# A change to a kernel

A Trainium2 kernel in Tile. Each change is traced through the code before it is run; then its result is given, and at the end why.

## The inputs

From the reference program:

~~~python
D_MODEL = 1024
BATCH = 1
SEQ = 256
DEPTH = 1
SSM_GROUP = 16
SSM_STATE = 64
SSM_WIDTH = D_MODEL // 2
SSM_GROUPS = SSM_WIDTH // SSM_GROUP
HEAD_DIM = 64
N_HEADS = D_MODEL // HEAD_DIM
N_KV = N_HEADS // 4
HPG = N_HEADS // N_KV
ATTN_WIDTH = N_HEADS * HEAD_DIM
KV_WIDTH = N_KV * HEAD_DIM
CMP_BLOCK = 32
CMP_STRIDE = 16
CMP_HIDDEN = 4 * HEAD_DIM
SLC_BLOCK = 64
SLC_TOPK = 16
WINDOW = 512
Q_CHUNK = 64
FORCED_SCORE = 1e4
IN_WIDTH = ATTN_WIDTH + 6 * KV_WIDTH + 3 * N_HEADS + SSM_WIDTH + 2 * D_MODEL
N_GROUPS = 4
EXP_PER_GROUP = 8
N_EXPERTS = N_GROUPS * EXP_PER_GROUP
TOPK_IN_GROUP = 2
D_EXPERT = D_MODEL // 4
MOE_BLOCK = 128
EPS = 1e-6
NEG = -1e30
kernel_name = "hybrid_s5_nsa_hmoe_adaln"
~~~

The reference program's inputs, by name, type and shape:

~~~text
x: float32 [1, 256, 1024]
c: float32 [1, 1024]
ada_w: float32 [1, 1024, 6144]
ada_b: float32 [1, 6144]
norm1_g: float32 [1, 1024]
w_in: float32 [1, 1024, 5168]
ssm_lam_re: float32 [1, 32, 64]
ssm_lam_im: float32 [1, 32, 64]
ssm_log_dt: float32 [1, 32]
ssm_b_re: float32 [1, 32, 64, 16]
ssm_b_im: float32 [1, 32, 64, 16]
ssm_c_re: float32 [1, 32, 16, 64]
ssm_c_im: float32 [1, 32, 16, 64]
ssm_d: float32 [1, 32, 16]
ssm_w_glu: float32 [1, 512, 512]
ssm_w_o: float32 [1, 512, 1024]
nsa_cmp_pos: float32 [1, 2, 32, 64]
nsa_cmp_w1: float32 [1, 2, 2048, 256]
nsa_cmp_w2: float32 [1, 2, 256, 64]
nsa_w_o: float32 [1, 1024, 1024]
w_out: float32 [1, 1024, 1024]
norm2_g: float32 [1, 1024]
moe_w_group: float32 [1, 1024, 4]
moe_b_group: float32 [1, 4]
moe_w_expert: float32 [1, 1024, 32]
moe_b_expert: float32 [1, 32]
moe_w_gate: float32 [1, 32, 1024, 256]
moe_w_up: float32 [1, 32, 1024, 256]
moe_w_down: float32 [1, 32, 256, 1024]
final_g: float32 [1024]
~~~

## The kernel

This version passes the check below. Parts that the changes do not touch are left out, as marked.

~~~python
import math
from contextlib import ExitStack, nullcontext
import concourse.bass as bass
import concourse.tile as tile
from concourse import mybir
from concourse.bass import ds
from concourse._compat import with_exitstack
F32 = mybir.dt.float32
F32R = mybir.dt.float32r
BF16 = mybir.dt.bfloat16
AF = mybir.ActivationFunctionType
ALU = mybir.AluOpType
AX = mybir.AxisListType
PSUM = bass.MemoryType.PSUM
# ... lines 15 to 23 left out
NW = 4
QUADS = [(e, 4, 32) for e in range(NW, NE, 4)]
BLOCKS = QUADS[:2] + [(0, 2, 64)] + QUADS[2:3] + [(2, 2, 64)] + QUADS[3:]
# ... lines 27 to 41 left out
WIN = ["ks", "kw", "vs", "vw", "q0", "q1", "q2", "q3",
       "ga0", "gs0", "ga1", "gs1", "ga2", "gs2", "ga3", "gs3"]
@with_exitstack
def hybrid(ctx: ExitStack, tc: tile.TileContext, A, out, dbg=None, stop=None):
    nc = tc.nc
    V, S, G, T = nc.vector, nc.scalar, nc.gpsimd, nc.tensor
# ... lines 48 to 53 left out
    ringA = ctx.enter_context(tc.tile_pool(name="ringA", bufs=NA))
# ... lines 55 to 59 left out
    def room(name, e, shape, pool=None):
# ... lines 61 to 65 left out
        for s_ in shape:
            n *= s_
# ... lines 68 to 72 left out
        def tile(self, shape, dt, name, tag):
            return proj.tile(shape, dt, name=name, tag=self.tag_)
    def load(src, shape, name, pool=None):
        v = room(name, "", shape, pool)
        nc.sync.dma_start(v, src)
        return v
    prs = ctx.enter_context(ExitStack())
    proj = prs.enter_context(tc.tile_pool(name="proj", bufs=1))
# ... lines 81 to 93 left out
    for b in range(2):
        nc.sync.dma_start(x[:, b], A["x"][b])
        if b == 0:
            nc.sync.dma_start(pk[:, 0:NPK0], A["pk"][:, 0:NPK0])
    pkb = pp.tile([128, 1024], F32, name="pkb")
    win = {}
    def load_win(nm):
        if nm not in win:
            win[nm] = load(A["win"][WIN.index(nm)], [8, 256], f"win_{nm}")
    ada1, slab = [], []
    set_rings([Late("whi"), Late("wlo")] + [ringA] * NA)
    for k in range(8):
        ada1.append(load(A["adat"][k], [8, 256], f"ada1_{k}"))
        if k == 1:
            nc.sync.dma_start(pkb, A["pk"][:, NPK1:NPK])
        if k == 6:
            nc.sync.dma_start(pk[:, NPK0:NPK1], A["pk"][:, NPK0:NPK1])
        if k % 2 == 0:
            two = room("slab", k, [2, 1024])
        nc.sync.dma_start(two[:, k % 2], A["w4"][k])
        slab.append(two[:, k % 2])
    rb = cp.tile([1, 36], F32, name="rb")
    nc.sync.dma_start(rb, A["rb"])
# ... lines 117 to 150 left out
    V.tensor_scalar(maskc1, cend, tq, NEG, op0=ALU.is_gt, op1=ALU.mult)
    V.memset(maskc1[:, 15:16], NEG)
    rowv = cp.tile([128, 1], F32, name="rowv")
    V.tensor_scalar(rowv, tq, 31.0, None, op0=ALU.is_ge)
# ... lines 155 to 165 left out
    for b in range(2):
        V.tensor_scalar(tok1[:, b], tq.to_broadcast([128, 2]), 128.0 * b + 1.0, None, op0=ALU.add)
    def rsqrt1(o, last, part, pool, nm):
# ... lines 169 to 171 left out
        V.tensor_scalar(v_, last, part, 1.0 / D, op0=ALU.add, op1=ALU.mult)
        V.tensor_scalar(h_, last, part, -0.5 / D, op0=ALU.add, op1=ALU.mult)
        V.tensor_scalar(o.bitcast(I32), v_.bitcast(I32), -0.5, 1597463007.0, op0=ALU.mult, op1=ALU.add)
        for _ in range(3):
# ... lines 176 to 181 left out
    V.tensor_scalar(ct, ct, 0.5, 0.5, op0=ALU.mult, op1=ALU.add)
    V.tensor_mul(ct, ct, P("c"))
    V.tensor_copy(csb, ct.unsqueeze(2).to_broadcast([128, 8, 32]))
# ... lines 185 to 200 left out
    def mod_sum(slot, vec, k, tag):
        pm_k = bank(f"pm{vec}{k}", tag)
        for j in range(2):
            for t in range(4):
                T.matmul(pm_k[32 * t:32 * t + 32, 0:256], lhsT=csb[:, 2 * t + j], rhs=slot[:, 2 * t + j], start=j == 0, stop=j == 1, tile_position=(0, 32 * t))
# ... lines 206 to 215 left out
    hTh = proj.tile([128, 8, 256], F32R, name="hTh", tag="hTh")
    hTl = proj.tile([128, 8, 256], F32R, name="hTl", tag="hTl")
    whi = proj.tile([128, 2, 1024], F32R, name="whi", tag="whi")
# ... lines 219 to 225 left out
    def split(src, nm, npart=2):
# ... lines 227 to 240 left out
        T.matmul(o, lhsT=ah, rhs=bh, start=start, stop=False)
        T.matmul(o, lhsT=ah, rhs=bl, start=False, stop=False)
        pe_last[0] = T.matmul(o, lhsT=al, rhs=bh, start=False, stop=stop)
    ADA = {"vc": 8, "ks": 9, "kw": 10, "vs": 11, "vw": 12, "ng": 13, "gs1": 14, "gs3": 15,
           "q0": 16, "gs0": 17, "q1": 18, "ga0": 19, "q2": 20, "ga1": 21, "q3": 22, "ga2": 23}
    SUM = {"ga0": 16, "q2": 17, "ga1": 18, "gs2": 19, "ga2": 20, "ga3": 21, "nwo1": 22, "nwo3": 23}
    def tick(nm):
        while mod_due:
            with tc.issue_after(pe_last[0].ins):
                mod_end(*mod_due.pop(0))
        if nm in ADA:
            with tc.issue_after((pool_last if ADA[nm] > 15 else pe_last)[0].ins):
                ada_next(ADA[nm])
        if nm in SUM:
# ... lines 255 to 257 left out
    def proj_T(nm):
# ... lines 259 to 261 left out
        for k in range(8):
            for m in range(2):
                c = slice(128 * m, 128 * m + 128)
                mm3(o[:, m], w[k][0][:, c], w[k][1][:, c], hTh[:, k], hTl[:, k], k + m == 0, k + m == 8)
        tick(nm if nm != "q0" else "")
        return o
    def proj_N(nm):
# ... lines 269 to 271 left out
        for k in range(8):
            for b in range(2):
                sl = slice(128 * b, 128 * b + 128)
# ... lines 275 to 281 left out
    def ada_next(sl):
        if sl < 16:
            p_ = mod_sum(load(A["adat"][sl], [8, 256], f"ada_{sl}"), 2, sl - 8, "s")
            if early[0]:
                mod_due.append(p_)
# ... lines 287 to 290 left out
        for h in range(2):
            w = adt[:, h]
            G.dma_start(w, A["adat"][sl][:, 4 * h:4 * h + 4])
# ... lines 294 to 301 left out
    def ada_sum(sl):
        with tc.issue_after(pe_last[0].ins):
# ... lines 304 to 312 left out
    def rows(p_):
# ... lines 314 to 316 left out
        hfs.append(hf)
# ... lines 318 to 322 left out
    for k in range(8):
        if k < 6:
            pms.append(mod_sum(ada1[k + 2], 0, k + 2, "s"))
# ... lines 326 to 360 left out
        V.tensor_scalar(ebits, n_, 127.0, 8388608.0, op0=ALU.add, op1=ALU.mult)
        V.tensor_scalar(r_, q_, -1.0, 1.0, op0=ALU.mult, op1=ALU.add)
        V.reciprocal(r_, r_)
        V.scalar_tensor_tensor(r_, q_, 1.0, r_, op0=ALU.add, op1=ALU.mult)
# ... lines 365 to 376 left out
    V.tensor_scalar(q_, r_, 0.25, None, op0=ALU.mult)
# ... lines 378 to 383 left out
        V.scalar_tensor_tensor(sn, sn, a_, sh_, op0=ALU.add, op1=ALU.mult)
        V.scalar_tensor_tensor(cs_, cs_, b_, sh_, op0=ALU.add, op1=ALU.mult)
    V.scalar_tensor_tensor(sn, sn, 1.0, q_, op0=ALU.add, op1=ALU.mult)
    V.scalar_tensor_tensor(cs_, cs_, -0.5, sh_, op0=ALU.add, op1=ALU.mult)
    V.tensor_scalar(cs_, cs_, 1.0, None, op0=ALU.add)
    for _ in range(2):
        V.tensor_mul(q_, sn, sn)
        V.scalar_tensor_tensor(sn, sn, 2.0, cs_, op0=ALU.mult, op1=ALU.mult)
# ... lines 392 to 425 left out
    def bc(a):
        return a.unsqueeze(2).to_broadcast([128, 16, 16])
# ... lines 428 to 439 left out
    for hv in range(2):
        ps_, cs = slice(64 * hv, 64 * hv + 64), slice(16 * hv, 16 * hv + 16)
        for r in range(2):
            S.copy(B0[ps_, :, r, cs], cur[r][ps_])
    for j in range(4):
# ... lines 445 to 448 left out
        for hv in range(2):
            ps_ = slice(64 * hv, 64 * hv + 64)
# ... lines 451 to 453 left out
    for gq in range(8):
        pst = bank(f"pst{gq}", "pt").rearrange("p (a b) -> p a b", a=4)
        for i in range(4):
            T.transpose(pst[:, i], bw[:, 2 * gq + i // 2, i % 2], ident)
        S.copy(Wt[:, 2 * gq:2 * gq + 2].rearrange("p a b c -> p (a b) c"), pst)
    pwt = pp.tile([128, 2, 4, 2, 16], F32, name="pwt")
    def times(o, a, b):
        n = b.shape[1]
        p1, p2 = pwt[:, 0, 0:n], pwt[:, 1, 0:n]
        for p_, r in ((p1, 0), (p2, 1)):
            V.tensor_tensor(p_, a[:, r].unsqueeze(1).unsqueeze(2).to_broadcast([128, n, 2, 16]), b, op=ALU.mult)
# ... lines 465 to 467 left out
    later.enter_context(tc.issue_after(rows_last[0].ins))
# ... lines 469 to 481 left out
    for i_ in range(3):
# ... lines 483 to 485 left out
        V.tensor_copy(aS[:, i_, 0], sq[:, 0:1].to_broadcast([128, 2, 16]))
# ... lines 487 to 503 left out
    for j in range(5):
# ... lines 505 to 508 left out
        for hv in range(2):
            ps_ = slice(64 * hv, 64 * hv + 64)
# ... lines 511 to 514 left out
    G.tensor_mul(skip, ident[0:32, 0:32].unsqueeze(1).to_broadcast([32, 16, 32]), P("dskip")[0:32].unsqueeze(2).to_broadcast([32, 16, 32]))
    G.memset(Tt, 0.0)
    pst = bank("pst2", "pt").rearrange("p (a b) -> p a b", a=4)
    for gi in range(4):
        for r in range(3):
            for q in range(4):
                gp = 4 * gi + q
                if r < 2:
                    T.matmul(pst[32 * q:32 * q + 32, gi], lhsT=B0[:, gp, r], rhs=Vc[:, gp, r, 0:128], start=r == 0, stop=False, tile_position=(0, 32 * q))
                else:
                    T.matmul(pst[32 * q:32 * q + 32, gi, 0:32], lhsT=ident[0:32, 0:32], rhs=skip[:, gp], start=False, stop=True, tile_position=(0, 32 * q))
    cws = [load(A["cw1"][n], [8, 256], f"cw1_{n}") for n in range(2)]
    prep.close()
    adar = ctx.enter_context(tc.tile_pool(name="adar", bufs=1))
    adt = adar.tile([128, 2048], F32, name="adt", tag="w").rearrange("p (h t n) -> p h t n", h=2, t=4)
    ringE = ctx.enter_context(tc.tile_pool(name="ringE", bufs=NE_))
# ... lines 531 to 539 left out
    def sc8(a):
        return a.unsqueeze(3).to_broadcast([128, 2, 16, 8])
    sctv = [sp.tile([128, 2, 16, 8], F32, name=f"sctv{i}") for i in range(2)]
    def scan():
        for k in range(1, 8):
            for gh in range(2):
                e, sa, sb, g_ = (G, sct, sct2, slice(0, 10)) if gh == 0 else (V, *sctv, slice(10, 16))
# ... lines 547 to 557 left out
        for i_, d in enumerate((1, 2, 4)):
# ... lines 559 to 561 left out
            G.tensor_mul(ra, aS[:, i_, 0].unsqueeze(3).to_broadcast([128, 2, 16, n_]), R[:, 0:2, :, 1:1 + n_])
            G.tensor_mul(rb_, aS[:, i_, 1].unsqueeze(3).to_broadcast([128, 2, 16, n_]), R[:, 1:3, :, 1:1 + n_])
# ... lines 564 to 575 left out
    at = ap_.enter_context(tc.tile_pool(name="at", bufs=1))
# ... lines 577 to 582 left out
    for i, nm in enumerate(("kc", "vc")):
# ... lines 584 to 597 left out
    with tc.issue_after(kv_last.ins):
# ... lines 599 to 603 left out
        V.tensor_scalar(tmp, tmp, 0.044715, 1.0, op0=ALU.mult, op1=ALU.add)
        V.tensor_mul(tmp, tmp, ps_)
        S.activation(tmp2, tmp, AF.Tanh, scale=GELU_C)
        V.scalar_tensor_tensor(o, tmp2, 1.0, ps_, op0=ALU.add, op1=ALU.mult)
# ... lines 608 to 611 left out
    def keys(nm, offs):
        o = proj_T(nm)
        for gp in range(2):
            own = slice(64 * gp, 64 * gp + 64)
            for b in range(2):
                src = o[own, :, 128 * b:128 * b + 128]
                for hv in range(2):
                    hs = slice(64 * hv, 64 * hv + 64)
                    dst = KS[hs].rearrange("p (m two) t -> p m two t", two=2)[:, :, gp, offs[b]:offs[b] + 128]
                    S.copy(dst, src)
                V.tensor_sub(KL[own].rearrange("p (m two) t -> p m two t", two=2)[:, :, gp, offs[b]:offs[b] + 128], src,
                             f32(KS[own].rearrange("p (m two) t -> p m two t", two=2)[:, :, gp, offs[b]:offs[b] + 128]))
    keys("ks", (128, 0))
    pc = psb.tile([128, 512], F32, name="pc", tag="pt", bufs=2)
    for n in range(4):
        if n > 1:
            cws.append(load(A["cw1"][n], [8, 256], f"cw1_{n}"))
# ... lines 629 to 631 left out
        for kd in range(2):
# ... lines 633 to 636 left out
            else:
                V.tensor_tensor(blk[:, kd, :, :, 0:15], k8[:, 4 * (n % 2):4 * (n % 2) + 4, :, n // 2:n // 2 + 15],
                                P("pos")[:, 4 * n:4 * n + 4].unsqueeze(2).unsqueeze(3).to_broadcast([128, 4, 4, 15]), op=ALU.add)
        for c in range(4):
            for kd in range(2):
                T.matmul(pc[64 * kd:64 * kd + 64, 0:256], lhsT=blk[:, kd, c].rearrange("p g n -> p (g n)"), rhs=cw[:, 4 * kd + c],
                         start=n + c == 0, stop=n + c == 6, tile_position=(0, 64 * kd))
# ... lines 644 to 659 left out
    for g in range(4):
        gs = slice(64 * (g % 2), 64 * (g % 2) + 64)
# ... lines 662 to 683 left out
    for i, nm in enumerate(("vs", "vw")):
        o = proj_N(nm)
        S.copy(vv[:, i], o)
    wng = load(A["wng"], [8, 48], "wng")
# ... lines 688 to 698 left out
    V.tensor_scalar(gt, gt, 0.5, 0.5, op0=ALU.mult, op1=ALU.add)
# ... lines 700 to 707 left out
    def outputs(o, hb, tl):
        for jj in range(4):
            for m in range(3):
                for q in range(4):
# ... lines 712 to 717 left out
                    y_last[0] = T.matmul(dst, lhsT=lw, rhs=rw, start=m == 0, stop=m == 2, tile_position=(0, 32 * q))
# ... lines 719 to 722 left out
        of = o.rearrange("p m t -> p (m t)")
# ... lines 724 to 728 left out
    with tc.issue_after(y_last[0].ins):
        q0 = proj_T("q0")
# ... lines 731 to 735 left out
    for i, vec in enumerate((2, 5)):
        nc.sync.dma_start(gb[i], A["ada_b"][:, 1024 * vec:1024 * vec + 1024].to_broadcast([128, 1024]))
# ... lines 738 to 743 left out
    def glu():
        wg_ = load(A["glu"], [4, 512], "glu")
        zs = []
        for mh in range(2):
            wg = split(wg_[:, :, 256 * mh:256 * mh + 256], f"glu{mh}", 1)
            zs.append(mmtile(f"z{mh}").rearrange("p (m t) -> p m t", m=2))
            for k in range(4):
                for m in range(2):
                    c = slice(128 * m, 128 * m + 128)
                    mm3(zs[mh][:, m], wg[k][0][:, c], wg[k][1][:, c], yTh[:, k], yTl[:, k], k + m == 0, k + m == 4)
        for mh in range(2):
# ... lines 755 to 757 left out
            S.activation(za, flat(zs[mh]), AF.Tanh, scale=0.5)
# ... lines 759 to 767 left out
    def ssm_out(n):
        gate(f"gs{n}")
        t = tg[f"gs{n}"]
        w = split(load(A["wso"][n], [4, 256], f"wso{n}"), f"wso{n}", 1)
        o = mmtile(f"p2_{n}").rearrange("p (m t) -> p m t", m=2)
        for k in range(4):
            for m in range(2):
                c = slice(128 * m, 128 * m + 128)
                mm3(o[:, m], w[k][0][:, c], w[k][1][:, c], yTh[:, k], yTl[:, k], k + m == 0, k + m == 4)
        V.scalar_tensor_tensor(t, t, 1.0, flat(o), op0=ALU.add, op1=ALU.mult)
    FILL = ((lambda: ssm_out(0),), (lambda: gate("ga0"), lambda: ssm_out(1)), (lambda: gate("ga1"), lambda: ssm_out(2)),
            (lambda: gate("ga2"), lambda: gate("ga3"), lambda: ssm_out(3)))
    for qc in range(4):
        G2_, ip = qc // 2, qc % 2
        o = proj_T(f"q{qc}") if qc else q0
        QS = aw.tile([128, 2, 2, 256], F32R, name=f"QS{qc}", tag="QS", bufs=2)
        for gp in range(2):
            own, oth = slice(64 * gp, 64 * gp + 64), slice(64 - 64 * gp, 128 - 64 * gp)
            S.copy(QS[own, :, gp], o[own])
            V.tensor_sub(QS[oth, :, gp], o[own], f32(QS[own, :, gp]))
        if qc == 0:
            tick("q0")
# ... lines 790 to 793 left out
        for ii in range(2):
            for gp in range(2):
                g = 2 * G2_ + gp
                h = 4 * g + 2 * ip + ii
                own = slice(64 * gp, 64 * gp + 64)
# ... lines 799 to 802 left out
                def score(s_, t0, c0, n, masks):
                    T.matmul(s_[:, 0:n], lhsT=QS[:, ii, gp, t0:t0 + 128], rhs=KS[:, g, c0:c0 + n], start=True, stop=False)
                    T.matmul(s_[:, 0:n], lhsT=QS[:, ii, gp, t0:t0 + 128], rhs=KL[:, g, c0:c0 + n], start=False, stop=False)
                    for z, (a_, b_, m_) in enumerate(masks):
                        T.matmul(s_[:, a_:b_], lhsT=identb, rhs=m_, start=False, stop=z == len(masks) - 1)
# ... lines 808 to 839 left out
            for z, (kd, kb, c0, q0) in enumerate(((0, 0, 0, 0), (1, 0, 256, 0), (0, 1, 512, 128), (1, 1, 640, 128))):
                for gp in (1, 0):
                    g = 2 * G2_ + gp
                    with nullcontext() if gp else tc.issue_after(pv.ins):
                        pv = T.matmul(po[64 * gp:64 * gp + 64, ii, q0:256], lhsT=vv[:, kd, kb, 64 * g:64 * g + 64], rhs=pTs[gp][:, c0:c0 + 256 - q0],
                                      start=z + ii == 0, stop=False, tile_position=(0, 64 * gp))
        cst = aw.tile([128, 2, 4], F32, name=f"cst{qc}", tag="cst", bufs=2)
        cst2 = aw.tile([128, 2, 4], F32, name=f"cst2{qc}", tag="cst2", bufs=2)
        V.tensor_reduce(cst, SC, axis=AX.X, op=ALU.max)
        V.tensor_tensor(SC, SC, cst.unsqueeze(3).to_broadcast([128, 2, 4, 16]), op=ALU.subtract)
        S.activation(SC, SC, AF.Exp, scale=0.125)
        V.tensor_reduce(cst, SC, axis=AX.X, op=ALU.add)
# ... lines 852 to 856 left out
        V.tensor_tensor(SC, SC, cst2.unsqueeze(3).to_broadcast([128, 2, 4, 16]), op=ALU.mult)
# ... lines 858 to 862 left out
        for ii in range(2):
            for gp in range(2):
                T.matmul(po[64 * gp:64 * gp + 64, ii], lhsT=vcz[:, G2_, 2 * ii + gp], rhs=pTc, start=False, stop=ii == 1, tile_position=(0, 64 * gp))
# ... lines 866 to 869 left out
    nwo = [load(A["nwo"][m], [8, 256], f"nwo{m}") for m in range(3)]
# ... lines 871 to 876 left out
    ringD = ctx.enter_context(tc.tile_pool(name="ringD", bufs=ND))
    nwo.append(load(A["nwo"][3], [8, 256], "nwo3", ringD))
    wout = [load(A["wout"][n], [8, 256], f"wout{n}", ringD if n < 2 else None) for n in range(4)]
# ... lines 880 to 882 left out
    g1b, g2b = gb
    wr = P("wr").rearrange("p (k e) -> p k e", k=8)
    wrs = mp.tile([128, 8, 36], F32, name="wrs")
    V.tensor_tensor(wrs, wr, G2.unsqueeze(2).to_broadcast([128, 8, 36]), op=ALU.mult)
    mgh = mg.tile([128, 8, 256], F32R, name="mgh")
    mgl = mg.tile([128, 8, 256], F32R, name="mgl")
    for m4 in range(4):
# ... lines 890 to 892 left out
        for k in range(8):
            for m in range(2):
                c = slice(128 * m, 128 * m + 128)
                mm3(o1[:, m], w1s[k][0][:, c], w1s[k][1][:, c], oTh[:, k], oTl[:, k], k + m == 0, k + m == 8)
        tick(f"nwo{m4}")
        V.scalar_tensor_tensor(ta, ta, 1.0, flat(o1), op0=ALU.add, op1=ALU.mult)
# ... lines 899 to 912 left out
    ringF = ctx.enter_context(tc.tile_pool(name="ringF", bufs=NF, side="right"))
    pbs.close()
    pm_ = ctx.enter_context(tc.tile_pool(name="pm_", bufs=1, space=PSUM))
# ... lines 916 to 918 left out
    def x2_T(n, b, xT):
        px = pm_.tile([128, 2, 128], F32, name=f"px{n}{b}", tag=f"acc{n % 2}{b}")
# ... lines 921 to 923 left out
        pl_due.append((n, b, xT))
# ... lines 925 to 927 left out
    for n in range(4):
        wo = split(wout[n], f"wout{n}")
        cs = slice(256 * n, 256 * n + 256)
        tmp = mg.tile([128, 2, 256], F32, name=f"x2t{n}", tag="x2t", bufs=1)
        xT = mg.tile([128, 2, 256], F32, name=f"xT{n}", tag="xT", bufs=2)
        for b in range(2):
            sl = slice(128 * b, 128 * b + 128)
# ... lines 935 to 937 left out
            with tc.issue_after(pe_last[0].ins):
                if pl_due:
                    x2_logits(*pl_due.pop(0))
                if px_due:
                    x2_T(*px_due.pop(0))
# ... lines 943 to 945 left out
            px_due.append((n, b, xT))
    x2_T(*px_due.pop(0))
    while pl_due:
        x2_logits(*pl_due.pop(0))
    acc = [[pm_.tile([128, 512], F32, name=f"acc{b}{h}", tag=f"acc{b}{h}") for h in range(2)] for b in range(2)]
    with tc.issue_after(pe_last[0].ins):
        for h in range(2):
            for b in range(2):
                T.matmul(acc[b][h], lhsT=perm, rhs=x[:, b, 512 * h:512 * h + 512], start=True, stop=False)
    dbg("x2", x)
    if stop == "x2":
        return
    rq = ctx.enter_context(ExitStack())
    rp = rq.enter_context(tc.tile_pool(name="rp", bufs=1, side="right"))
    mo = cp
    low8 = wr.rearrange("p k e -> p (k e)")[:, 0:64].rearrange("p (i j) -> p i j", i=8)
    V.tensor_tensor(low8, desc.unsqueeze(1).to_broadcast([128, 8, 8]), desc.unsqueeze(2).to_broadcast([128, 8, 8]), op=ALU.is_gt)
    rstd2 = rp.tile([128, 2], F32, name="rstd2")
    part = rp.tile([128, 2], F32, name="part")
    V.tensor_reduce(part, ss2[:, :, 0:3], axis=AX.X, op=ALU.add)
    V.tensor_scalar(part, part, D * EPS, None, op0=ALU.add)
    for b in range(2):
        rsqrt1(rstd2[:, b:b + 1], ss2[:, b, 3:4], part[:, b:b + 1], rp, f"r2{b}")
    lg = rp.tile([128, 2, 36], F32, name="lg")
    for b in range(2):
        V.scalar_tensor_tensor(lg[:, b], plg[:, b], rstd2[:, b:b + 1], rbias, op0=ALU.mult, op1=ALU.add)
    pas.close()
    pmr = ctx.enter_context(tc.tile_pool(name="pmr", bufs=1, space=PSUM, side="right"))
    for h in range(2):
        for b in range(2):
            f_ = slice(512 * h, 512 * h + 512)
            S.activation(x[:, b, f_], x[:, b, f_], AF.Copy, scale=rstd2[:, b:b + 1])
    def rt_(name, shape):
        return rp.tile([128, 2] + shape, F32, name=name)
    def bc3(a_, n):
        return a_.unsqueeze(2).to_broadcast([128, 2, n])
    def rank(vals, n, nm):
        cmp_ = csb.rearrange("p a b -> p (a b)")[:, 0:4 * n * n].rearrange("p (b i z j) -> p b i z j", b=2, i=n, z=2)
        r_ = rt_("rank" + nm, [n])
        one, oth = vals.unsqueeze(3).to_broadcast([128, 2, n, n]), vals.unsqueeze(2).to_broadcast([128, 2, n, n])
        V.tensor_tensor(cmp_[:, :, :, 1], one, oth, op=ALU.is_equal)
        V.tensor_tensor(cmp_[:, :, :, 0], one, oth, op=ALU.is_lt)
        V.tensor_tensor(cmp_[:, :, :, 1], cmp_[:, :, :, 1], low8[:, 0:n, 0:n].unsqueeze(1).to_broadcast([128, 2, n, n]), op=ALU.mult)
        V.tensor_reduce(r_, cmp_.rearrange("p b i z j -> p b i (z j)"), axis=AX.X, op=ALU.add)
        return r_
    gl = lg[:, :, 0:4]
    grank, goh, em, el = rank(gl, 4, "g"), rt_("goh", [4]), rt_("em", [4, 8]), rt_("el", [8])
    V.tensor_scalar(goh, grank, 0.5, None, op0=ALU.is_lt)
    gob = goh.unsqueeze(3).to_broadcast([128, 2, 4, 8])
    V.tensor_tensor(em, lg[:, :, 4:36].rearrange("p b (g e) -> p b g e", g=4), gob, op=ALU.mult)
    V.tensor_reduce(el, em.rearrange("p b g e -> p b e g"), axis=AX.X, op=ALU.add)
    erank, sel, msel = rank(el, 8, "e"), rt_("sel", [8]), rt_("msel", [32])
    V.tensor_scalar(sel, erank, 1.5, None, op0=ALU.is_lt)
    rw = mo.tile([128, 2, 2, 32], F32, name="rw")
    rk1, wsel = rw[:, 0], rw[:, 1]
    mselb = rp.tile([128, 2, 32], BF16, name="mselb")
    for m_ in (mselb, msel):
        V.tensor_tensor(m_.rearrange("p b (g e) -> p b g e", g=4), sel.unsqueeze(2).to_broadcast([128, 2, 4, 8]), gob, op=ALU.mult)
    prk = pmr.tile([128, 512], F32, name="prk", tag="dn1")[:, 0:96].rearrange("p (a e) -> p a e", a=3)
    T.matmul(prk[:, 0], lhsT=ltri, rhs=mselb[:, 0], start=True, stop=False)
    T.matmul(prk[:, 1], lhsT=ltri, rhs=mselb[:, 1], start=False, stop=False)
    T.matmul(prk[:, 1], lhsT=onesb, rhs=mselb[:, 0], start=False, stop=False)
    T.matmul(prk[:, 2], lhsT=onesb, rhs=mselb[:, 0], start=False, stop=False)
    T.matmul(prk[:, 2], lhsT=onesb, rhs=mselb[:, 1], start=False, stop=True)
    V.scalar_tensor_tensor(rk1[:, :, 0:NW], prk[:, 0:2, 0:NW], 1.0, msel[:, :, 0:NW], op0=ALU.add, op1=ALU.mult)
    V.scalar_tensor_tensor(rk1[:, :, NW:NE], prk[:, 0:2, NW:NE], CAP - 31.0, msel[:, :, NW:NE], op0=ALU.add, op1=ALU.mult)
    room_ = proj.tile([128, 2048], F32, name="room_", tag="wlo")
    xe = room_[:, 0:1024].rearrange("p (k s) -> p k s", k=8)
    O2 = room_[:, 1024:1536].rearrange("p (h b s) -> p h b s", h=2, b=2)
    OT2 = room_[:, 1536:2048].rearrange("p (h d) -> p h d", h=2)
    ty2 = g1b.rearrange("p (h d) -> p h d", h=2)
    count, due, dve_last, dve_half, act_last = [0], [], [None], [None], [None]
    def masks(i):
        e0, n, s_ = BLOCKS[i]
        O4 = O2[:, i % 2].rearrange("p b (e s) -> p b e s", e=n)
        for b in range(2):
            V.tensor_tensor(O4[:, b], rk1[:, b, e0:e0 + n].unsqueeze(2).to_broadcast([128, n, s_]), itok1[:, CAP - s_:CAP].unsqueeze(1).to_broadcast([128, n, s_]), op=ALU.is_equal)
        return O2[:, i % 2]
    own = mo.tile([128, 3, 4], F32, name="own")
    V.memset(own, 0.0)
# ... lines 1026 to 1032 stand in the diff
    t2 = pk[:, 0:512].rearrange("p (h d) -> p h d", h=2)
# ... lines 1034 to 1043 stand in the diff
                S.activation(xe[:, k, 0:S_], pg[:, k % 2, 0:S_], AF.Identity, bias=sh2[:, k:k + 1], scale=G2[:, k:k + 1])
            else:
# ... lines 1046 to 1051 stand in the diff
            T.matmul(pm, lhsT=O[:, b, 0:M], rhs=mt[:, b], start=b == 0, stop=b == 1)
        ws = mw.tile([128, 2], F32, name=f"ws{nm}", tag="ws", bufs=4)
        wt = mw.tile([128, 4], F32, name=f"wt{nm}", tag="wt")
        V.tensor_mul(wt[0:M], pm[:, 0:4], mine[0:M])
# ... lines 1056 to 1100 stand in the diff
                    zs = slice(256 * z, 256 * z + 256) if last else slice(0, 512)
                    for b in range(2):
# ... lines 1103 to 1111 stand in the diff
        V.tensor_reduce(gm, gl, axis=AX.X, op=ALU.max)
        V.tensor_tensor(gtmp, gl, bc3(gm, 4), op=ALU.subtract)
        S.activation(gtmp, gtmp, AF.Exp)
        V.tensor_scalar(o1, erank, 0.5, None, op0=ALU.is_lt)
        V.tensor_sub(o2, sel, o1)
        V.tensor_reduce(m1, el, axis=AX.X, op=ALU.max)
        V.tensor_tensor(etmp, o2, el, op=ALU.mult)
        V.tensor_reduce(m2, etmp, axis=AX.X, op=ALU.add)
        V.tensor_sub(m2, m2, m1)
        S.activation(m2, m2, AF.Exp)
        V.tensor_reduce(gsum, gtmp, axis=AX.X, op=ALU.add)
        V.reciprocal(gsum, gsum)
        V.tensor_scalar(m1, m2, 1.0, None, op0=ALU.add)
        V.reciprocal(m1, m1)
        V.tensor_mul(m1, m1, gsum)
        V.tensor_mul(m2, m2, m1)
        V.tensor_tensor(o1, o1, bc3(m1, 8), op=ALU.mult)
        V.tensor_tensor(o2, o2, bc3(m2, 8), op=ALU.mult)
        V.tensor_add(o1, o1, o2)
        V.tensor_tensor(wsel.rearrange("p b (g e) -> p b g e", g=4), o1.unsqueeze(2).to_broadcast([128, 2, 4, 8]), gob, op=ALU.mult)
        meta = mo.tile([128, 2, 8, 5], F32, name="meta")
        V.tensor_copy(meta[:, :, :, 0:4], wsel.rearrange("p b (q e) -> p b q e", e=4))
        V.tensor_copy(meta[:, :, :, 4], tok1[:, :, 0:1].to_broadcast([128, 2, 8]))
        dbg("rk1", rk1)
        dbg("wsel", wsel)
        cnt = mo.tile([128, 32], I32, name="cnt")
        last_ = rp.tile([128, 32], F32, name="last_")
        V.tensor_copy(last_[:, 0:NW], prk[:, 2, 0:NW])
        V.tensor_scalar(last_[:, NW:NE], prk[:, 2, NW:NE], CAP - 32.0, None, op0=ALU.add)
        V.tensor_copy(cnt, last_)
        cmx = mo.tile([128, 1], I32, name="cmx")
        V.tensor_reduce(cmx, last_, axis=AX.X, op=ALU.max)
# ... lines 1144 to 1174 stand in the diff
    rstd3 = mo.tile([128, 2], F32, name="rstd3")
    part3 = mo.tile([128, 2], F32, name="part3")
    def squares():
        for h in range(2):
            for b in range(2):
                S.activation(room_[:, 512 * b:512 * b + 512], acc[b][h], AF.Square, accum_out=ss3[:, b, h:h + 1])
            if h == 0:
                V.tensor_scalar(part3, ss3[:, :, 0], D * EPS, None, op0=ALU.add)
    with tc.issue_after(act_last[0].ins):
        squares()
    cmax = nc.values_load(cmx[0:1, 0:1], min_val=0, max_val=256 + CAP - 32)
    with tc.If(cmax > CAP):
        with tc.For_i(0, NE) as e:
            ce = nc.values_load(cnt[0:1, ds(e, 1)], min_val=0, max_val=256 + CAP - 32)
            for blk_ in range(1, 256 // CAP + 1):
                with tc.If(ce > CAP * blk_):
                    nm = f"g{blk_}"
                    gu_ = [load(A["egu"][ds(e, 1), :, 4 * h:4 * h + 4].rearrange("o p k n -> p (o k) n"), [4, 512], f"gu{nm}{h}") for h in range(2)]
                    dn_ = load(A["edn"][ds(e, 1)].rearrange("o p k n -> p (o k) n"), [2, 1024], f"ed{nm}")
                    rc = mw.tile([128, 2, 2, 1], F32, name=f"rc{nm}", tag="rc")
                    V.tensor_copy(rc, rw[:, :, :, ds(e, 1)])
                    V.tensor_scalar(rc[:, 0], rc[:, 0], -float(CAP * blk_), None, op0=ALU.add)
                    gm_ = mw.tile([128, 2, 5], F32, name=f"gm{nm}", tag="gm")
                    V.tensor_copy(gm_[:, :, 0:1], rc[:, 1])
                    for z in (1, 3):
# ... lines 1200 to 1211 stand in the diff
    ov = out[0].rearrange("(b p) d -> b p d", b=2)
    for b, c0, n in ((0, 0, 512), (0, 512, 512), (1, 0, 512), (1, 512, 512)):
        c, a_ = slice(c0, c0 + n), acc[b][c0 // 512][:, c0 % 512:c0 % 512 + n]
        if (b, c0) == (1, 0):
            S.activation(x[:, b, c], a_, AF.Copy, scale=rstd3[:, b:b + 1])
            G.tensor_mul(x[:, b, c], x[:, b, c], fg[:, c])
        else:
            V.scalar_tensor_tensor(x[:, b, c], a_, rstd3[:, b:b + 1], fg[:, c], op0=ALU.mult, op1=ALU.mult)
        nc.sync.dma_start(ov[b][:, c], x[:, b, c])
    return
def _lay(i):
    import numpy as np
    def kp(a):
        return a.reshape(-1, 128).T
    pk = {}
    pk["c"] = kp(i["c"][0])
    pk["ada_b"] = kp(i["ada_b"][0])[:, [*range(16), *range(24, 40), *range(16, 24), *range(40, 48)]]
    pk["n1g"] = kp(i["norm1_g"][0])
    pk["n2g"] = kp(i["norm2_g"][0])
    pk["lam_re"] = kp(i["ssm_lam_re"][0].reshape(-1))
    pk["lam_im"] = kp(i["ssm_lam_im"][0].reshape(-1))
    pk["log_dt"] = kp(np.repeat(i["ssm_log_dt"][0], 64))
    for n in ("re", "im"):
        pk["b_" + n] = i["ssm_b_" + n][0].reshape(16, 128, 16).transpose(1, 0, 2).reshape(128, 256)
        pk["c_" + n] = i["ssm_c_" + n][0].transpose(0, 2, 1).reshape(16, 128, 16).transpose(1, 0, 2).reshape(128, 256)
    pk["dskip"] = np.tile(i["ssm_d"][0].reshape(16, 32).T, (4, 1))
    pk["pos"] = kp(i["nsa_cmp_pos"][0].reshape(-1))
    w2 = i["nsa_cmp_w2"][0].reshape(2, 2, 128, 64).transpose(0, 2, 1, 3)
    pk["w2k"] = np.concatenate([w2[0], w2[0]], axis=-1).reshape(128, 256)
    pk["w2v"] = w2[1].reshape(128, 128)
    pk["wr"] = np.concatenate([i["moe_w_group"][0], i["moe_w_expert"][0]], axis=1).reshape(8, 128, 36).transpose(1, 0, 2).reshape(128, 288)
    o = {"pk": np.concatenate([pk[n] for n in _PK], axis=1)}
    w = i["w_in"][0]
    qc = [w[:, (8 * g + 4 * gp + ii) * 64:(8 * g + 4 * gp + ii) * 64 + 64] for g in range(2) for ii in range(4) for gp in range(2)]
    q = np.concatenate(qc, axis=1)
    cols = {"u0": w[:, 2608:2864], "u1": w[:, 2864:3120]}
    for n, nm in enumerate(("kc", "vc", "ks", "vs", "kw", "vw")):
        cols[nm] = w[:, 1024 + 256 * n:1280 + 256 * n]
    for n in range(4):
        cols[f"q{n}"] = q[:, 256 * n:256 * n + 256]
        cols[f"ga{n}"] = w[:, 3120 + 256 * n:3376 + 256 * n]
        cols[f"gs{n}"] = w[:, 4144 + 256 * n:4400 + 256 * n]
    o["w4"] = np.stack([cols[n].reshape(8, 128, 256) for n in WIN4]).transpose(1, 2, 0, 3).reshape(8, 128, 1024)
    o["win"] = np.stack([cols[n].reshape(8, 128, 256).transpose(1, 0, 2) for n in WIN])
    o["wng"] = w[:, 2560:2608].reshape(8, 128, 48).transpose(1, 0, 2)
    o["cw1"] = i["nsa_cmp_w1"][0].reshape(2, 4, 4, 128, 256).transpose(1, 3, 0, 2, 4).reshape(4, 128, 8, 256)
    o["glu"] = i["ssm_w_glu"][0].reshape(4, 128, 512).transpose(1, 0, 2)
    o["wso"] = i["ssm_w_o"][0].reshape(4, 128, 4, 256).transpose(2, 1, 0, 3)
    nw = i["nsa_w_o"][0].reshape(2, 2, 4, 64, 4, 256)
    o["nwo"] = nw.transpose(4, 1, 3, 0, 2, 5).reshape(4, 128, 8, 256)
    o["wout"] = i["w_out"][0].reshape(8, 128, 4, 256).transpose(2, 1, 0, 3)
    gu = np.concatenate([i["moe_w_gate"][0].reshape(32, 8, 128, 256), i["moe_w_up"][0].reshape(32, 8, 128, 256)], axis=-1)
    o["egu"] = gu.transpose(0, 2, 1, 3)
    o["edn"] = i["moe_w_down"][0].reshape(32, 2, 128, 1024).transpose(0, 2, 1, 3)
    n = (NE - NW) // 4
    o["egq"] = gu[NW:].reshape(n, 4, 8, 128, 512).transpose(0, 2, 3, 1, 4)
    o["edq"] = i["moe_w_down"][0][NW:].reshape(n, 4, 2, 128, 4, 256).transpose(0, 4, 3, 1, 2, 5).reshape(n, 4, 128, 8, 256)
    o["rb"] = np.concatenate([i["moe_b_group"][0], i["moe_b_expert"][0]])[None]
    aw = i["ada_w"][0].reshape(8, 128, 6, 8, 128)
    two = [aw[:, :, (v, v + 1)][:, :, :, k].reshape(8, 128, 256) for v in (0, 3) for k in range(8)]
    one = [aw[:, :, v, 2 * n:2 * n + 2].reshape(8, 128, 256) for v in (2, 5) for n in range(4)]
    o["adat"] = np.stack([a.transpose(1, 0, 2) for a in two + one])
    o["x"] = i["x"][0].reshape(2, 32, 4, 1024).transpose(0, 2, 1, 3).reshape(2, 128, 1024)
    o["ada_b"] = i["ada_b"]
    o["fg"] = i["final_g"][None]
    return {n: np.ascontiguousarray(a) for n, a in o.items()}
def kernel(**inputs):
    import numpy as _np
    import concourse.bacc as _bacc
    import concourse.tile as _tile
    from concourse import mybir as _mybir
    from concourse.bass_utils import run_bass_kernel_spmd as _run
    nc = _bacc.Bacc("TRN2", target_bir_lowering=False, num_devices=1)
    arrays, A = {}, {}
    for name, a in _lay({n: _np.asarray(v) for n, v in inputs.items()}).items():
        arrays[f"in_{name}_dram"] = a
        A[name] = nc.dram_tensor(f"in_{name}_dram", a.shape, _mybir.dt.from_np(a.dtype), kind="ExternalInput").ap()
    out = nc.dram_tensor("out_0_dram", (1, L, D), F32, kind="ExternalOutput").ap()
    with _tile.TileContext(nc, schedule_with_timeline_sim=True) as tc:
        hybrid(tc, A, out)
    r = _run(nc, [arrays], core_ids=[0])
    return r.results[0]["out_0_dram"]
~~~

## The check

Each version is built for the chip and then run in the instruction-level simulator with its race detector on. The run must end, and the outputs must be finite and agree with the reference within bounds. A version can fail by a data race, a semaphore race, a deadlock, NaN or inf, wrong values, a read of memory that it has not written, or a refusal by the build. The simulator fills memory that was never written with NaN and refuses most reads of bytes that still belong to an earlier tile. Tile gives a tile its slot at its first write; tiles of one tag take their slots in the order in which the code first writes them, while other ready work may be reordered; a deadlock over slots is found when the kernel is built.

## Change 1, to the kernel above

~~~diff
--- before.py
+++ after.py
@@ -1026,7 +1026,7 @@
     for e in range(4):
         V.memset(own[64 * (e % 2):64 * (e % 2) + 64, e // 2, e:e + 1], 1.0)
         V.memset(own[32 * e:32 * e + 32, 2, e:e + 1], 1.0)
-    O_ = masks(0)
+    O_ = [masks(0)]
     mgs.close()
     mx = ctx.enter_context(ExitStack())
     mw = mx.enter_context(tc.tile_pool(name="mw", bufs=2))
@@ -1034,10 +1034,10 @@
     ringG = mx.enter_context(tc.tile_pool(name="ringG", bufs=NG))
     rest = rings[turn[0] % 6:] + rings[:turn[0] % 6]
     set_rings([adar, Late("hTh"), Late("hTl")] + rest[:4] + [ringD] + [ringF] * NF + [ringD] * 2 + rest[4:] + [Late("whi")] + [ringG] * NG)
-    def gather(O, S_, nm):
+    def gather(O, S_, nm, second="gu"):
         for k in range(8):
             if k % 2 == 0:
-                pg = pmr.tile([128, 512], F32, name=f"pg{nm}{k}", tag=("pg", "gu")[k // 2 % 2])[:, 0:256].rearrange("p (k s) -> p k s", k=2)
+                pg = pmr.tile([128, 512], F32, name=f"pg{nm}{k}", tag=("pg", second)[k // 2 % 2])[:, 0:256].rearrange("p (k s) -> p k s", k=2)
             for b in range(2):
                 T.matmul(pg[:, k % 2, 0:S_], lhsT=x[:, b, 128 * k:128 * k + 128], rhs=O[:, b, 0:S_], start=b == 0, stop=b == 1)
             if k % 2:
@@ -1046,6 +1046,8 @@
                 dve_last[0] = V.tensor_scalar(xe[:, k, 0:S_], pg[:, k % 2, 0:S_], G2[:, k:k + 1], sh2[:, k:k + 1], op0=ALU.mult, op1=ALU.add)
             if k == 3:
                 dve_half[0] = dve_last[0]
+            if k % 2:
+                yield
     def slots(M, O, mt, mine, nm):
         pm = pmr.tile([128, 512], F32, name=f"pmeta{nm}", tag="pg")[0:M, 0:5]
         for b in range(2):
@@ -1056,45 +1058,52 @@
         V.tensor_reduce(ws[0:M, 0:1], wt[0:M], axis=AX.X, op=ALU.add)
         V.tensor_copy(ws[0:M, 1:2], pm[:, 4:5])
         return ws
-    def ffn_block(n_e, s_, ws, wgu, wdn, nm, last, then=None):
+    def ffn_block(n_e, s_, ws, wgu, wdn, nm, last, pieces=None, then=None):
         M = s_ * n_e
         gu = pmr.tile([128, 512], F32, name=f"gu{nm}", tag="gu")
         for k in range(8):
-            if last and due and k == 4:
-                due.pop()()
+            if pieces and k in (0, 2, 4):
+                for _ in range(2 if k == 0 else 1):
+                    next(pieces)
             for e in range(n_e):
                 r = slice(s_ * e, s_ * e + s_)
                 gl_ = T.matmul(gu[r], lhsT=xe[:, k, r], rhs=wgu(e, k), start=k == 0, stop=k == 7, tile_position=(0, s_ * e))
-        if due:
-            with tc.issue_after(gl_.ins):
-                due.pop()()
+        ws = ws()
         OT = OT2[:, count[0] % 2]
         V.tensor_scalar(OT[0:M], itok1[0:M], ws[0:M, 1:2], None, op0=ALU.is_equal)
         t = t2[:, count[0] % 2]
         count[0] += 1
+        back = None
+        if due:
+            with tc.issue_after(gl_.ins):
+                back = due.pop()()
         S.activation(t[0:M], gu[0:M, 0:256], AF.Tanh, scale=0.5)
         V.scalar_tensor_tensor(t[0:M], t[0:M], 1.0, gu[0:M, 0:256], op0=ALU.add, op1=ALU.mult)
         V.tensor_tensor(t[0:M], t[0:M], gu[0:M, 256:512], op=ALU.mult)
         if then:
             then()
+        if back:
+            back()
         pa_ = pmr.tile([128, 512], F32, name=f"pa{nm}", tag="dn1")[:, 0:256].rearrange("p (c t) -> p c t", c=2)
         for c in range(2):
             T.transpose(pa_[:, c, 0:M], t[0:M, 128 * c:128 * c + 128], ident[0:M, 0:M])
         ac = mw.tile([128, 2, 128], F32, name=f"ac{nm}", tag="ac")
         S.activation(ac[:, :, 0:M], pa_[:, :, 0:M], AF.Copy, scale=0.5)
         nz = 2 if n_e == 4 else 1
-        for h in range(2):
-            dn = (pmr if h else pm_).tile([128, 512], F32, name=f"dn{nm}{h}", tag=f"dn{h}")
-            ty = ty2[:, h]
-            for z in range(nz):
-                zs = slice(512 // nz * z, 512 // nz * (z + 1))
-                for c in range(2):
-                    for e in range(n_e):
-                        r = slice(s_ * e, s_ * e + s_)
-                        T.matmul(dn[r, zs], lhsT=ac[:, c, r], rhs=wdn(e, c, nz * h + z), start=c == 0, stop=c == 1, tile_position=(0, s_ * e))
-                if last or z == nz - 1:
-                    zs = zs if last else slice(0, 512)
-                    act_last[0] = V.scalar_tensor_tensor(ty[0:M, zs], dn[0:M, zs], ws[0:M, 0:1], g2b[0:M, 512 * h + zs.start:512 * h + zs.stop], op0=ALU.mult, op1=ALU.mult)
+        def down():
+            for h in range(2):
+                dn = (pmr if h else pm_).tile([128, 512], F32, name=f"dn{nm}{h}", tag=f"dn{h}")
+                ty = ty2[:, h]
+                for z in range(nz):
+                    zs = slice(512 // nz * z, 512 // nz * (z + 1))
+                    for c in range(2):
+                        for e in range(n_e):
+                            r = slice(s_ * e, s_ * e + s_)
+                            T.matmul(dn[r, zs], lhsT=ac[:, c, r], rhs=wdn(e, c, nz * h + z), start=c == 0, stop=c == 1, tile_position=(0, s_ * e))
+                    if last or z == nz - 1:
+                        zs = zs if last else slice(0, 512)
+                        act_last[0] = V.scalar_tensor_tensor(ty[0:M, zs], dn[0:M, zs], ws[0:M, 0:1], g2b[0:M, 512 * h + zs.start:512 * h + zs.stop], op0=ALU.mult, op1=ALU.mult)
+            return sums
         def sums():
             for h in range(2):
                 for z in range(2 if last else 1):
@@ -1103,9 +1112,9 @@
                         sl = slice(128 * b, 128 * b + 128)
                         T.matmul(acc[b][h][:, zs], lhsT=OT[0:M, sl], rhs=ty2[0:M, h, zs], start=False, stop=last and z == 1)
         if last:
-            sums()
+            down()()
         else:
-            due.append(sums)
+            due.append(down)
     def weights():
         gm, gtmp, gsum, m1, m2 = rt_("gm", []), rt_("gtmp", [4]), rt_("gsum", []), rt_("m1", []), rt_("m2", [])
         o1, o2, etmp = rt_("o1", [8]), rt_("o2", [8]), rt_("etmp", [8])
@@ -1144,31 +1153,43 @@
         return meta, cnt, cmx
     def prepared(i):
         e0, n_e, _ = BLOCKS[i]
-        gather(O_, 128, f"q{i}")
-        if i == 0:
+        if i:
+            for _ in gather(O_[0], 128, f"q{i}"):
+                pass
+        else:
             with tc.issue_after(dve_half[0].ins):
                 rest_.append(weights())
             rq.close()
-        return slots(128, O_, rest_[0][0][:, :, e0 // 4], own[:, 2 if n_e == 4 else e0 % 4 // 2], f"q{i}")
-    rest_, wss = [], []
+        return slots(128, O_[0], rest_[0][0][:, :, e0 // 4], own[:, 2 if n_e == 4 else e0 % 4 // 2], f"q{i}")
+    rest_, wss, edn = [], [], {}
+    def downs(i):
+        e0, n_e, _ = BLOCKS[i]
+        if n_e == 2:
+            w = [load(A["edn"][e0 + e], [2, 1024], f"ed{e0 + e}") for e in range(n_e)]
+            edn[i] = lambda e, c, q: w[e][:, c, 512 * q:512 * q + 512]
+        else:
+            w = [load(A["edq"][(e0 - NW) // 4, q], [8, 256], f"eq{e0}{q}") for q in range(4)]
+            edn[i] = lambda e, c, q: w[q][:, 2 * e + c]
     for i, (e0, n_e, s_) in enumerate(BLOCKS):
         last = i == len(BLOCKS) - 1
         if last:
             fg = load(A["fg"].to_broadcast([128, 1024]), [1024], "fg")
         if n_e == 2:
             egu = [[load(A["egu"][e0 + e][:, 4 * h:4 * h + 4], [4, 512], f"gu{e0 + e}{h}") for h in range(2)] for e in range(n_e)]
-            edn = [load(A["edn"][e0 + e], [2, 1024], f"ed{e0 + e}") for e in range(n_e)]
         else:
             egu = [load(A["egq"][(e0 - NW) // 4, k], [4, 512], f"gq{e0}{k}") for k in range(8)]
-            edn = [load(A["edq"][(e0 - NW) // 4, q], [8, 256], f"eq{e0}{q}") for q in range(4)]
-        if i == 0:
-            wss.append(prepared(0))
-        if not last:
-            with tc.issue_after(dve_last[0].ins):
-                O_ = masks(i + 1)
+        for j in ([i - 1] if i else []) + ([i] if last else []):
+            downs(j)
         wgu = (lambda e, k: egu[e][k // 4][:, k % 4]) if n_e == 2 else lambda e, k: egu[k][:, e]
-        wdn = (lambda e, c, q: edn[e][:, c, 512 * q:512 * q + 512]) if n_e == 2 else lambda e, c, q: edn[q][:, 2 * e + c]
-        ffn_block(n_e, s_, wss[i], wgu, wdn, f"q{e0}", last, None if last else lambda: wss.append(prepared(i + 1)))
+        pieces = None if i else gather(O_[0], 128, "q0", "dn1")
+        def mine():
+            if not i:
+                wss.append(prepared(0))
+            if not last:
+                with tc.issue_after(dve_last[0].ins):
+                    O_[0] = masks(i + 1)
+            return wss[i]
+        ffn_block(n_e, s_, mine, wgu, lambda e, c, q, i=i: edn[i](e, c, q), f"q{e0}", last, pieces, None if last else lambda: wss.append(prepared(i + 1)))
     _, cnt, cmx = rest_[0]
     set_rings([ringF])
     ss3 = mo.tile([128, 2, 2], F32, name="ss3")
@@ -1200,12 +1221,14 @@
                         V.tensor_copy(gm_[:, :, z:z + 2], tok1)
                     O = O2[:, 0]
                     V.tensor_tensor(O[:, :, 0:64], rc[:, 0].to_broadcast([128, 2, 64]), itok1[:, 0:64].unsqueeze(1).to_broadcast([128, 2, 64]), op=ALU.is_equal)
-                    gather(O, 64, nm)
+                    for _ in gather(O, 64, nm):
+                        pass
                     for b in range(2):
                         for h in range(2):
                             V.tensor_copy(ty2[:, b], acc[b][h])
                             T.matmul(acc[b][h], lhsT=ident, rhs=ty2[:, b], start=True, stop=False)
-                    ffn_block(1, 64, slots(64, O, gm_, own[:, 0], nm), lambda e_, k: gu_[k // 4][:, k % 4], lambda e_, c, q: dn_[:, c, 512 * q:512 * q + 512], nm, True)
+                    ws_ = slots(64, O, gm_, own[:, 0], nm)
+                    ffn_block(1, 64, lambda: ws_, lambda e_, k: gu_[k // 4][:, k % 4], lambda e_, c, q: dn_[:, c, 512 * q:512 * q + 512], nm, True)
         squares()
     for b in range(2):
         rsqrt1(rstd3[:, b:b + 1], ss3[:, b, 1:2], part3[:, b:b + 1], mo, f"r3{b}")
~~~

### Trace

Step 1. The hunks, in order.
- `O_` becomes the one-element list `[masks(0)]`.
- `gather` takes `second="gu"`, which names the `pmr` tag of its k=2 and k=6 tiles. It becomes a generator with a `yield` at odd k.
- `ffn_block` takes `pieces` and calls `ws()` after its gate/up matmuls. It wraps the down projection in `down`, which returns `sums`. Buffers touched: `OT2`, `t2`, `ty2`, `ac`; PSUM tags `gu`, `dn0`, `dn1`.
- At the end, `down()()` runs for the last block and `due.append(down)` for the others.
- `prepared` runs a gather only for i > 0. For i = 0 it keeps only `weights()`, `rq.close()` and `slots`.
- `downs(i)` loads the down weights one block late into the dict `edn`. The block loop passes `gather(O_[0], 128, "q0", "dn1")` as pieces for block 0.
- The overflow path exhausts its generator and passes `lambda: ws_`.

Step 2. Does the generator supply every `xe[:, k]` before its reader? It yields at k = 1, 3, 5, 7. In block 0 the gate loop calls `next` twice at k=0, so `xe` 0..3 exist. Once more at k=2 gives 4 and 5, and once at k=4 gives 6 and 7. The last trips, k=6 and 7, read planes written at k=4. There are four calls for four yields, so no StopIteration occurs. The `dve_half[0] = dve_last[0]` line at k==3 stands before that trip's `yield`, so it is set by the second call, ahead of `prepared(0)`. The data side is sound.

Step 3. Which PSUM slots does this first gather use? `tag=("pg", second)[k // 2 % 2]` gives k=0 -> `pg`, k=2 -> `dn1`, k=4 -> `pg`, k=6 -> `dn1`. The block's own `gu` tile holds tag `gu` from its first matmul at k=0, and that explains the new name. The pool is `tc.tile_pool(name="pmr", bufs=1, ...)`, one slot per tag. Who holds `dn1` when the k=2 tile wants it? The line `prk = pmr.tile([128, 512], F32, name="prk", tag="dn1")` took it for the rank matmuls.

Step 4. When does `prk` end? Its readers are:
- the two `rk1` writes, issued before `masks(0)`;
- inside `weights()`, `V.tensor_copy(last_[:, 0:NW], prk[:, 2, 0:NW])` and `V.tensor_scalar(last_[:, NW:NE], prk[:, 2, NW:NE], ...)`.

A tile is released only after all of its accessors, so the slot stays with `prk` until those two Vector instructions have run. In the code they now come after the gather: `weights()` is called from `prepared(0)`, which `mine` calls at `ws = ws()`, after the whole gate loop. In the old code it also came after the gather, but that gather used `pg` and `gu`, and the next `dn1` tile was `pa_`, after `weights()`.

Step 5. Could the scheduler hoist the two `prk` readers ahead of the k=2 tile? Other ready work may be reordered, so the late code position alone does not settle it. The call reads:
`with tc.issue_after(dve_half[0].ins): rest_.append(weights())`.
Each Vector instruction traced in that block gets an edge to `dve_half[0]`, and both readers are `V.` instructions, so they must follow it.

Step 6. Which instruction is `dve_half[0]`? Under `if k % 2:` the odd planes go to `S.activation`, while the even ones go to `dve_last[0] = V.tensor_scalar(xe[:, k, 0:S_], pg[:, k % 2, 0:S_], ...)`. At k=3 the last Vector one is k=2. It reads `pg[:, 0]` of the tile made at k=2, named `pgq02`, with tag `dn1`.

Step 7. Closing the chain with these names:
- The matmul for k=2 first writes `pgq02` and needs the one `dn1` slot.
- The slot needs the release of `prk`.
- The release needs the two `last_` instructions.
- Those have an edge to `dve_half[0]`.
- `dve_half[0]` reads `pgq02`, so it needs the k=2 matmul.

This is a cycle with no free choice in it. The order of tiles within the tag cannot rescue it, since `prk` was written first and has only one slot. Even if the slot went to `pgq02` at the `rk1` reads, the `last_` copies would read another tile's bytes; but the release takes all accessors, so the wait comes first. The build finds this while allocating slots.

Step 8. Correction to a possible escape: is `dve_half` perhaps left from an earlier gather? It starts as `[None]`, and block 0's gather is the first to run, so the value is that k=2 instruction. No escape there.

Step 9. The deferred `down`, briefly. Block 1 runs `down(0)` through `due.pop()()` after its `gu` matmuls. It reads `ac` of block 0, and `mw` has bufs=2, so `ac` of block 1 takes the other slot. `OT` and `t` alternate on `count`: block 0's `OT` is in half 0 and block 1's is in half 1, and `back()` runs `sums(0)` before block 2 rewrites half 0. `ty2` is written by `down(0)` and read by `sums(0)` before `down(1)` writes it. `ws` has bufs=4. `due` is empty once the last block has popped its predecessor and called `down()()` itself, so the overflow path finds nothing pending.

Step 10. Names and closures. `edn[i]` for block i is filled by `downs(i)` at the top of trip i+1, before `down(i)` runs; the last trip fills both. The lambda binds `i=i`, and each `w` belongs to its own `downs` call. `mine` and `then` run inside the same trip, so their free `i` is current. `wss[0]` is appended before its return. `dn0` and `dn1` in block 1: `down(0)` writes `dn1` before `pa_` of block 1 takes it, and no edge points back. The load order now puts the gate/up weights of block i+1 before the down weights of block i. The ring sizes are in left-out lines, so ring pressure is not judged.

Step 11. Weighing. The arithmetic and the one-block delay hold up on paper. The `dn1` cycle does not depend on the schedule, since it rests on one slot, a full-accessor release and an explicit issue edge. It is met at build time, before any value is computed. The forecast is a deadlock over the `dn1` slot between `prk` and the k=2 gather tile.

Verdict before the run: it deadlocks (chance of passing: 4 in 100).

### Result

The version deadlocked.

~~~text
DeadlockException: Deadlock detected!
Tile gu11_4683 (needed by I-4684, InstDMACopy from kernel.py::77) is waiting for a slot of tag 'hTl' of pool 'proj' (bufs=1); all of that tag's slots are held by gq42_4366.
Tile gq121_4799 (needed by I-4800, InstDMACopy from kernel.py::77) is waiting for a slot of tag 'w' of pool 'ringF' (bufs=5); all of that tag's slots are held by gq80_4533, gq81_4535, gq82_4537, gq83_4539, gq84_4541.
Tile gq120_4797 (needed by I-4798, InstDMACopy from kernel.py::77) is waiting for a slot of tag 'w' of pool 'ringD' (bufs=3); all of that tag's slots are held by gq47_4376, gq85_4543, gq86_4545.
Tile eq80_4685 (needed by I-4686, InstDMACopy from kernel.py::77) is waiting for a slot of tag 'w' of pool 'ringA' (bufs=5); all of that tag's slots are held by gq43_4368, gq44_4370, gq45_4372, gq46_4374, gq87_4547.
Tile ed1_4815 (needed by I-4816, InstDMACopy from kernel.py::77) is waiting for a slot of tag 'w' of pool 'ringE' (bufs=1); all of that tag's slots are held by eq40_4549.
Tile gu20_4913 (needed by I-4914, InstDMACopy from kernel.py::77) is waiting for a slot of tag 'whi' of pool 'proj' (bufs=1); all of that tag's slots are held by eq41_4551.
Tile gu21_4915 (needed by I-4916, InstDMACopy from kernel.py::77) is waiting for a slot of tag 'w' of pool 'ringG' (bufs=3); all of that tag's slots are held by eq42_4553, eq43_4555, gu00_4677.
Tile pgq02_4386 (needed by I-4387, InstMatmult from kernel.py::1042) is waiting for a slot of tag 'dn1' of pool 'pmr' (bufs=1); all of that tag's slots are held by prk_4334.
Tile eq120_4921 (needed by I-4922, InstDMACopy from kernel.py::77) is waiting for a slot of tag 'w' of pool 'adar' (bufs=1); all of that tag's slots are held by gu01_4679.
Tile eq121_4923 (needed by I-4924, InstDMACopy from kernel.py::77) is waiting for a slot of tag 'hTh' of pool 'proj' (bufs=1); all of that tag's slots are held by gu10_4681.
[cut]
~~~

## Trying a fix

Steps 3 to 7 found it: `pgq02_4386`, needed by I-4387, waits for the one `dn1` slot of `pmr`, held by `prk_4334`. The remaining printed waits are for weight slots; the list is cut. Reading `prk[:, 2]` into `last_` before the gather keeps the interleaving.

~~~diff
--- before.py
+++ after.py
@@ -1010,4 +1010,7 @@
     V.scalar_tensor_tensor(rk1[:, :, 0:NW], prk[:, 0:2, 0:NW], 1.0, msel[:, :, 0:NW], op0=ALU.add, op1=ALU.mult)
     V.scalar_tensor_tensor(rk1[:, :, NW:NE], prk[:, 0:2, NW:NE], CAP - 31.0, msel[:, :, NW:NE], op0=ALU.add, op1=ALU.mult)
+    last_ = rp.tile([128, 32], F32, name="last_")
+    V.tensor_copy(last_[:, 0:NW], prk[:, 2, 0:NW])
+    V.tensor_scalar(last_[:, NW:NE], prk[:, 2, NW:NE], CAP - 32.0, None, op0=ALU.add)
     room_ = proj.tile([128, 2048], F32, name="room_", tag="wlo")
     xe = room_[:, 0:1024].rearrange("p (k s) -> p k s", k=8)
@@ -1145,7 +1148,4 @@
         dbg("wsel", wsel)
         cnt = mo.tile([128, 32], I32, name="cnt")
-        last_ = rp.tile([128, 32], F32, name="last_")
-        V.tensor_copy(last_[:, 0:NW], prk[:, 2, 0:NW])
-        V.tensor_scalar(last_[:, NW:NE], prk[:, 2, NW:NE], CAP - 32.0, None, op0=ALU.add)
         V.tensor_copy(cnt, last_)
         cmx = mo.tile([128, 1], I32, name="cmx")
~~~

All readers of `prk` now stand outside the block tied to `dve_half[0]`, so its slot frees before `pgq02`. `last_` stays in `rp`, which is closed only after `weights()` reads it, and needs no further bytes. The 21 ring places exceed the 17 loads of the last trip, and `fg` lands on `whi`, clear of the overflow ring. What remains is a second slot or pool fault that the first one hid; the PSUM tag order shows none. Chance of passing: 87 in 100.

The patched version passed the check.

The run confirms that reading `prk` ahead of the gather removes the deadlock, and that no second fault stops the check; the patched version was not run on a chip. The patch cures the fault and keeps the `dn1` tag and the delayed `down`. It gives up only the late place of two small Vector instructions. That `fg` lands on `whi` rests on the left-out body of `room`. The printed waits fit a `room` that takes the 21 places in turn, and counting on in that order puts `fg` on `whi`, but the pass alone does not prove it.

## Why change 1 failed

The deciding rule comes from the code and from how Tile frees slots: a tile keeps its slot until all its accessors have run, and `tc.issue_after` may hold the last of them back; with `bufs=1` its tag has no other slot. In the passing kernel the same edge and the same late readers of `prk` were harmless, because the gather used `pg` and `gu`, so `dn1` was next wanted by `pa_`, after `weights()`.

On a chip. The build stops while the instructions are being ordered, so no program exists and nothing reaches a chip.

The trace in hindsight. The forecast was right. Step 7 decided it, joining the slot of steps 3 and 4 to the edge of steps 5 and 6. Step 10 left ring pressure open because ring sizes were in left-out lines; the message prints the sizes of `ringA`, `ringD`, `ringE`, `ringF` and `ringG`, and the patched version passes with the delayed `downs` order and the `fg` load unchanged. It also keeps the deferred `down` that steps 9 and 10 traced.

To carry over. When a change moves a tile onto another tag of a one-slot pool, find the slot's current holder and its last accessors. Then check whether a data dependency or an explicit `issue_after` edge puts any of them behind something that needs the new tile.
